# A change to a kernel

A Trainium2 kernel in raw Bass. Each change is traced through the code before it is run; then its result is given, and at the end why.

## The inputs

From the reference program:

~~~python
D_MODEL = 1024
BATCH = 1
SEQ = 256
DEPTH = 2
CHUNK = 64
NORM_EPS = 1e-6
ROPE_BASE = 10000.0
RET_HEADS = 4
RET_DK = 128
RET_DV = 128
RET_QK_W = RET_HEADS * RET_DK
RET_W = RET_HEADS * RET_DV
RET_GN_EPS = 1e-5
RWKV_HEAD = 64
RWKV_HEADS = 8
RWKV_W = RWKV_HEADS * RWKV_HEAD
RWKV_DECAY_LORA = 64
RWKV_AAA_LORA = 64
RWKV_GATE_LORA = 160
RWKV_GN_EPS = 64e-5
RWKV_SPLITS = (RWKV_W, 2 * RWKV_W, 3 * RWKV_W, 3 * RWKV_W + RWKV_DECAY_LORA, 3 * RWKV_W + RWKV_DECAY_LORA + RWKV_AAA_LORA)
RWKV_COLS = 3 * RWKV_W + RWKV_DECAY_LORA + RWKV_AAA_LORA + RWKV_GATE_LORA
MLA_HEADS = 8
MLA_Q_LORA = 256
MLA_KV_LORA = 128
MLA_NOPE = 64
MLA_ROPE = 32
MLA_V = 64
MLA_W = MLA_HEADS * MLA_V
Q_BLOCK = 128
N_BRANCH = 3
BRANCH_W = 512
IN_SIZES = (RET_QK_W, RET_QK_W, RET_W, RET_W, RWKV_COLS, MLA_Q_LORA, MLA_KV_LORA + MLA_ROPE, N_BRANCH * D_MODEL)
IN_SPLITS = tuple(np.cumsum(IN_SIZES)[:-1].tolist())
IN_COLS = sum(IN_SIZES)
D_FF = 2816
N_EXPERTS = 8
TOP_K = 2
~~~

The reference program's inputs, by name, type and shape:

~~~text
x: float32 [1, 256, 1024]
positions: int32 [1, 256]
attn_norm: float32 [2, 1024]
w_in: float32 [2, 1024, 7360]
rwkv_mu: float32 [2, 1824]
rwkv_w0: float32 [2, 512]
rwkv_w2: float32 [2, 64, 512]
rwkv_a0: float32 [2, 512]
rwkv_a2: float32 [2, 64, 512]
rwkv_g2: float32 [2, 160, 512]
rwkv_k_k: float32 [2, 512]
rwkv_k_a: float32 [2, 512]
rwkv_r_k: float32 [2, 8, 64]
rwkv_lnx_w: float32 [2, 512]
mla_q_norm: float32 [2, 256]
mla_w_qb: float32 [2, 256, 768]
mla_kv_norm: float32 [2, 128]
mla_w_kvb: float32 [2, 128, 1024]
w_branch: float32 [2, 3, 512, 1024]
w_o: float32 [2, 1024, 1024]
ffn_norm: float32 [2, 1024]
ffn_w_gate: float32 [1, 1024, 2816]
ffn_w_up: float32 [1, 1024, 2816]
ffn_w_down: float32 [1, 2816, 1024]
moe_router: float32 [1, 1024, 8]
moe_w_gate: float32 [1, 8, 1024, 3584]
moe_w_up: float32 [1, 8, 1024, 3584]
moe_w_down: float32 [1, 8, 3584, 1024]
final_norm: float32 [1024]
~~~

## The kernel

This version passes the check below. Parts that the changes do not touch are left out, as marked.

~~~python
import numpy as np
import concourse.bass as bass
from concourse import mybir
F32 = mybir.dt.float32
I32 = mybir.dt.int32
ALU = mybir.AluOpType
ACT = mybir.ActivationFunctionType
AX = mybir.AxisListType
P = 128
SEQ, D, DEPTH, CHUNK = 256, 1024, 2, 64
T = SEQ // P
KD = D // P
# ... lines 13 to 18 left out
DFF, NE, FE = 2816, 8, 3584
# ... lines 20 to 22 left out
BANKS = 8
SLOT = 4096
F32R = mybir.dt.float32r
HALF = SLOT // 2
# ... lines 27 to 30 left out
CAP = (64, 96)
GROUPS = (2, 3)
GROUP = 32
SEL = CAP[0] + CAP[1]
# ... lines 35 to 65 left out
    c["slots"] = np.tile(np.arange(1, max(CAP) + 1, dtype=np.float64), (P, 1))
    c["order"] = np.tile(np.array([1e6] + list(range(1, NE))), (P, 1))
    c["rank"] = np.tile(np.array([j // 2 if j % 2 else (NE // 2 - 1 + j // 2 if j else NE - 1) for j in range(NE)]), (P, 1))
    c["base"] = np.tile(np.array([SEL * (j // 2) + CAP[0] * (j % 2) - 1 for j in range(NE)]), (P, 1))
    c["caps"] = np.tile(np.array([CAP[j % 2] for j in range(NE)]), (P, 1))
# ... lines 71 to 73 left out
    c["experts"] = np.tile(np.arange(NE, dtype=np.float64), (P, 1))
# ... lines 75 to 80 left out
    return out, np.ascontiguousarray(np.concatenate([v.astype(np.float32) for v in c.values()], 1))
CONST_AT, CONST = constants()
# ... lines 83 to 87 left out
VEC_COLS = RWCOLS + 6 * W
# ... lines 89 to 108 left out
IN_PANELS = [(C_RWKV + 1536, LORA), (C_RWKV, 512), (C_RWKV + 512, 512), (C_RWKV + 1024, 512),
# ... lines 110 to 113 left out
    A, V = "act", "vec"
# ... lines 115 to 163 left out
JOBS = layer_jobs(0) + layer_jobs(1)
JOB_AT = {n: i for i, (n, _) in enumerate(JOBS)}
def place_jobs():
    bank_of, before, last = {}, {}, {b: -1 for b in range(BANKS)}
    for k, (name, _) in enumerate(JOBS):
# ... lines 169 to 175 stand in the diff
        last[b] = k
    return bank_of, before
BANK_OF, BEFORE = place_jobs()
PANELS = panels()
PAIRS = NE // 2
FURTHER = 6
# ... lines 182 to 196 stand in the diff
    if n >= SLOTS:
        return n - SLOTS + 1
    return max(m for m in range(2 * HALVES) if m % SLOTS == n) - 2 * HALVES + 1
class Own:
    def __init__(self, eng, name, step_sem, freed_sem):
        self.eng, self.name, self.step_sem, self.freed_sem = eng, name, step_sem, freed_sem
        self.count, self.last = {}, None
    def step(self, ins, sem=None):
        sem = sem or self.step_sem
        self.count[id(sem)] = self.count.get(id(sem), 0) + 1
        ins.then_inc(sem, 1)
        self.last = (sem, self.count[id(sem)])
# ... lines 209 to 212 left out
    def settle(self):
        self.eng.wait_ge(*self.last)
# ... lines 215 to 251 left out
        self.product_ready = new("product_ready")
        self.freed_act = new("freed_act")
        self.freed_vec = new("freed_vec")
# ... lines 255 to 286 left out
        self.merged_done = new("merged_done")
# ... lines 288 to 290 left out
        self.rwkv_done = new("rwkv_done")
        self.y_pairs_done = new("y_pairs_done")
        self.route_exp = new("route_exp")
# ... lines 294 to 296 left out
        self.sel_ready = new("sel_ready")
        self.ey_stored = new("ey_stored")
        self.place_ready = new("place_ready")
        self.index_ready = new("index_ready")
        self.back_loaded = new("back_loaded")
        self.pairs_ready = new("pairs_ready")
        self.half_done = new("half_done")
        self.gathered = new("gathered")
        self.act_xg_ready = new("act_xg_ready")
        self.vec_xg_ready = new("vec_xg_ready")
        self.silu_ready = new("silu_ready")
        self.glu_ready = new("glu_ready")
        self.turned = new("turned")
        self.eht_ready = new("eht_ready")
# ... lines 311 to 320 left out
def build(nc, x, positions, all_gains, w_in, rwkv_mu, rwkv_w0, rwkv_w2, rwkv_a0, rwkv_a2, rwkv_g2, rwkv_k_k,
# ... lines 322 to 332 left out
    gains = gain_cols[:, 0:DEPTH * 2 * KD].rearrange("p (l g c) -> p l g c", l=DEPTH, g=2)
# ... lines 334 to 336 left out
    stat = sb("stat", [P, 8, 16])
# ... lines 338 to 343 left out
    router = sb("router", [P, KD, NE])
# ... lines 345 to 357 left out
    E = at[0] + -(at[0] + VEC_COLS * 4) % even
    at[0] = E
    vec = sb("vec", [P, VEC_COLS])
# ... lines 361 to 430 left out
    NPAN = len(PANELS)
# ... lines 432 to 434 left out
    slots = [sb(f"slot{i}", [P, HALF], where=w) for i, w in enumerate(slot_at)]
    assert len(slots) == SLOTS
    xg = sb("xg", [P, KD, SEL], where=pr_at + 8192)
    sel = sb("sel", [P, T, SEL], where=pr_at + 8192 + KD * SEL * 4)
# ... lines 439 to 441 left out
    ehm = sb("ehm", [P, 2, 768], where=ehT_at + 10752)
    squares = sb("squares", [P, D], where=ehT_at)
    selT = sb("selT", [P, 3, SEQ], where=B + 40960)
    esg = sb("esg", [P, 768], where=E + 16384)
# ... lines 446 to 452 left out
    rt = tab("rt", [P, 16, T, NE])
    sel4 = tab("sel4", [P, T, 3 * P])
    spos = tab("spos", [P, T, ITEMS])
    comb = tab("comb", [P, T, ITEMS])
    onehot = tab("onehot", [P, NE, NE])
    pick = tab("pick", [P, T, NE, NE])
    pick2 = tab("pick2", [P, T, FURTHER, NE])
    dist = tab("dist", [P, FURTHER, NE])
    owns = tab("owns", [P, FURTHER, NE])
    left = tab("left", [P, FURTHER, NE])
    eight = tab("eight", [P, 16, NE])
    it_f = tab("it_f", [P, 16])
    place_f = tab("place_f", [P, 2, 2 * T])
    weight = tab("weight", [P, T])
    items = tab("items", [1, 16], I32)
    pairs_of = tab("pairs_of", [1, 4], I32)
# ... lines 469 to 473 left out
    def C(name, a=0, b=None):
        o, n = CONST_AT[name]
        return cst[:, o + a:o + (n if b is None else b)]
# ... lines 477 to 482 left out
    def each(ap, n=T):
        return ap.unsqueeze(1).to_broadcast([ap.shape[0], n, ap.shape[1]])
    def wide(ap, n):
        return ap.unsqueeze(len(ap.shape)).to_broadcast(list(ap.shape) + [n])
    psum = nc.alloc_psum_tensor("bank", [P, BANKS * 512], F32)
    banks = [psum[:, 512 * i:512 * i + 512] for i in range(BANKS)]
    TURN = 6 * 512
    s = Signals(nc)
    x_loaded = [nc.alloc_semaphore(f"x{t}_loaded") for t in range(T)]
    half_loaded = [nc.alloc_semaphore(f"half{i}_loaded") for i in range(SLOTS)]
# ... lines 493 to 495 left out
    FR = {e: freed_count(len(JOBS) - 1, e) for e in freed}
# ... lines 497 to 499 left out
    def read_out(eng, job):
        k = JOB_AT[job]
        eng.wait_ge(freed[JOBS[k][1]], freed_count(k, JOBS[k][1]))
    def used_up(n):
        kind, l, j, _ = PANELS[n]
        if kind == "ffn_down" and j < 5:
            return s.f_half_used, 12 + 2 * (j + 1)
        job = {"in": f"in{j}_1.{l}", "ffn_gate": f"fg{j}1.0", "ffn_up": f"fu{j}1.0", "ffn_down": "fd11.0",
               "lora": f"g1.{l}", "mla": f"mk11.{l}", "gate": f"gt{2 * j + 1}.{l}",
               "branch": f"br{j}11.{l}", "o": f"o{j}1.{l}"}[kind]
        return s.product_ready, JOB_AT[job] + 1
    FIRST_FFN = next(m for m, p in enumerate(PANELS) if p[0] == "ffn_gate")
    def ffn_half(q, ring=ring):
        width = FFN_COLS[q // 4] * 4 if q < 24 else FFN_COLS[(q - 24) // 2] // P * D // 2
# ... lines 514 to 516 left out
        width = IN_PANELS[q // 2][1] * KD // 2
# ... lines 518 to 530 left out
    def g_quarter_used(eng, l, n):
        if n % 4 == 3:
            eng.wait_ge(s.product_ready, JOB_AT[f"gt{n // 4 * 2 + 1}.{l}"] + 1)
# ... lines 534 to 541 left out
        return ring[:, m % RING, QUARTER * (n % 4):QUARTER * (n % 4) + QUARTER], m
    def done_halves(eng, pair, k, n):
# ... lines 544 to 554 stand in the diff
        eng.wait_ge(s.ey_stored, pair * 128 + (64 * k + 16))
# ... lines 556 to 563 left out
    @block.sync
# ... lines 565 to 571 stand in the diff
                sp.wait_ge(*used_up(n - RING))
            if n == PANELS.index(("gate", 0, 3, 1)):
                sp.dma_start(ey_rows[ALWAYS_STORED:EY_ROWS, :], zeros[:, :]).then_inc(s.ey_stored, 16)
            slot = ring[:, n % RING, :]
            sem = slot_loaded[n % RING]
            def cols(w, c0, width):
                k = w.shape[0] // P
                dst = slot[:, 0:k * width].rearrange("p (c n) -> p c n", c=k)
                sp.dma_start(dst, rows(w)[:, :, c0:c0 + width]).then_inc(sem, 16)
            if n < 2:
                c0, width = IN_PANELS[j]
                for part, loaded in ((slice(0, 4), s.early_loaded[n]), (slice(4, KD), sem)):
                    sp.dma_start(slot[:, part.start * width:part.stop * width].rearrange("p (c n) -> p c n", c=4),
                                 rows(w_in[l])[:, part, c0:c0 + width]).then_inc(loaded, 16)
# ... lines 586 to 596 left out
            elif kind == "mla":
                sp.dma_start(slot[:, 0:1536].rearrange("p (c n) -> p c n", c=2), rows(mla_w_qb[l])).then_inc(sem, 16)
                sp.dma_start(slot[:, 1536:2560], mla_w_kvb[l]).then_inc(sem, 16)
# ... lines 600 to 607 left out
            elif kind == "ffn_gate":
                cols(ffn_w_gate[0], 512 * j, FFN_COLS[j])
            elif kind == "ffn_up":
# ... lines 611 to 636 stand in the diff
                first_free(q)
            else:
                sp.wait_ge(s.half_done, q - SLOTS + 1)
            half(slice(0, 1), 0, q)
        sp.wait_ge(s.pairs_ready, 1)
        sp.wait_ge(s.items_ready, 1)
        sp_last = sp.value_load(pairs_of[0:1, 0:1], min_val=PAIRS - 1, max_val=ITEMS // 2 - 1)
        def item_halves(e, pair, k):
            for q in range(HALVES):
                sp.wait_ge(s.half_done, pair * (2 * HALVES) + freed_by(HALVES * k + q))
                half(bass.ds(e, 1), k, q)
                if q == 15:
                    rows_, groups = CAP[1 - k], GROUPS[1 - k]
                    sp.wait_ge(s.ey_ready, pair * 2 + (k + 1))
# ... lines 651 to 668 left out
    def _(pool):
# ... lines 670 to 673 left out
        own = Own(pool, "pool", s.pool_step, None)
# ... lines 675 to 685 left out
        for l in range(DEPTH):
# ... lines 687 to 729 left out
            for n in range(6):
                pool.wait_ge(s.k_hi_ready, 8 * l + n + 1)
                G.tensor_tensor(k_quarter(l, n, ring_lo)[0], k_quarter(l, n)[0], k_hi[n][:].bitcast(F32),
                                ALU.subtract).then_inc(s.k_lo_ready, 1)
        read_out(pool, "o11.1")
# ... lines 735 to 741 stand in the diff
        chosen = place_f[:, 0, :]
        placed = place_f[:, 1, :]
# ... lines 744 to 752 left out
    def _(act):
        own = Own(act, "act", s.act_step, s.freed_act)
        A = nc.scalar
# ... lines 756 to 761 left out
        def copy_out(job, dst, cols=None, rows_=P, scale=1.0):
# ... lines 763 to 770 left out
        for l in range(DEPTH):
# ... lines 772 to 1025 left out
            if l == 0:
                for q in range(2, 36):
# ... lines 1028 to 1044 left out
                    if q % 4 == 1 and 9 <= q <= 29:
                        j = (q - 9) // 4
                        k = FFN_COLS[j] // P
                        for t in range(T):
                            b = product(act, f"hT{j}{t}.0")
                            own.step(A.activation(hmT_hi[:, 4 * j:4 * j + k, t * P:(t + 1) * P],
                                                  b[:, 0:k * P].rearrange("p (c n) -> p c n", c=k), ACT.Copy),
# ... lines 1052 to 1080 stand in the diff
                    for g in (0, 2):
                        A.activation(ey[:, 256 * g:256 * g + 256], banks[3 + g][:, 0:256], ACT.Copy)\
                            .then_inc(s.act_last_ready, 1)
                else:
                    acc = psum[:, 1536:3072].rearrange("p (g n) -> p g n", g=3) if k else \
# ... lines 1086 to 1094 stand in the diff
                act.wait_ge(s.h_added, 2 * t + u + 1)
                part = t, slice(512 * u, 512 * u + 512)
# ... lines 1097 to 1101 left out
    def _(pe):
        M, TR = nc.tensor.matmul, nc.tensor.transpose
# ... lines 1104 to 1136 left out
        def project(job, lhs, slot, k, width, t, c0=0, row=None):
# ... lines 1138 to 1149 left out
        def keep_on(dst, n):
            for _ in range(n):
                M(dst[:, 0:128], ident, ident, start=True, stop=True)
# ... lines 1153 to 1559 left out
            def second_rows():
                read_out(pe, f"o11.{l}")
                for u in range(2):
                    transpose_rows(f"fT1{u}.{l}", h, 1, u, blocks=l == 1)
# ... lines 1564 to 1566 left out
                def turn(j):
                    k = FFN_COLS[j] // P
                    for t in range(T):
                        read_out(pe, f"fu{j}{t}.0")
                        b = bank(f"hT{j}{t}.0")
                        for c in range(k):
                            ins = TR(b[:, c * P:(c + 1) * P], hm[:, j % 2, t, c * P:(c + 1) * P], ident)
                        done(ins)
# ... lines 1575 to 1628 left out
                            ins.then_inc(s.f_half_used, 1)
# ... lines 1630 to 1674 stand in the diff
            pe.wait_ge(s.eht_ready, pair * 8 + (4 * k + r + 1))
            for g in range(GROUPS[k]):
                part = psum[:, TURN + width * g:TURN + width * g + width].rearrange("p (q n k) -> p n q k", q=4, k=GROUP)
                for n in range(width // P):
# ... lines 1679 to 1692 stand in the diff
                        pe.wait_ge(s.ey_ready, pair * 2 + (k + 1))
# ... lines 1694 to 1717 stand in the diff
                    if j == 3:
                        turn(pair, k, 3)
                    half(q)
                    w = slots[(HALVES * k + q) % SLOTS][:].rearrange("p (c q n) -> p c q n", c=2, q=4)
                    for c in range(2):
                        x = 2 * j + c
                        if x % 8 == 0:
                            pe.wait_ge(s.eht_ready, pair * 8 + (4 * k + x // 8 + 2))
                        for i in range(GROUPS[k]):
                            o = 1536 * k + 256 * (k + 1) * i
                            for p in range(4):
# ... lines 1729 to 1747 stand in the diff
                if t == 0:
# ... lines 1749 to 1755 left out
    def _(dve):
        own = Own(dve, "vec", s.vec_step, s.freed_vec)
        V = nc.vector
        step, settle, free = own.step, own.settle, own.free
        def tt(out_, a, b, op):
            return V.tensor_tensor(out_, a, b, op)
# ... lines 1762 to 2214 left out
        R = lambda i: rt[:, i, :, :]
# ... lines 2216 to 2226 left out
        step(tt(equal, equal, lower, ALU.mult))
        settle()
# ... lines 2229 to 2234 stand in the diff
        settle()
# ... lines 2236 to 2242 left out
        e8 = lambda i: eight[:, i, :]
        square = lambda a: a.unsqueeze(1).to_broadcast([P, NE, NE])
        by_tile = lambda a: a.unsqueeze(1).to_broadcast([P, T] + list(a.shape[1:]))
        by_item = lambda a, n: a.unsqueeze(2).to_broadcast([P, T, n, NE])
        stt = V.scalar_tensor_tensor
        ts = V.tensor_scalar
        def select(k, row):
# ... lines 2250 to 2260 stand in the diff
        settle()
        step(tt(pick[:, 0], square(e8(1)), wide(e8(1), NE), ALU.is_gt))
# ... lines 2263 to 2271 left out
        column = lambda a, i: a[:].rearrange("p t i -> p (t i)")[:, i]
# ... lines 2273 to 2288 left out
        for i in (1, 2):
            settle()
            step(stt(out=it_f[:, 0:1], in0=it_f[:, 4:5], scalar=2.0 * i + 0.5, in1=it_f[:, 0:1], op0=ALU.is_gt,
                     op1=ALU.add))
# ... lines 2293 to 2304 stand in the diff
        step(ts(e8(8), e8(4), -0.5, None, ALU.add))
        settle()
# ... lines 2307 to 2319 left out
        step(V.reduce_sum(ids[:, NE:ITEMS], left[:], AX.X))
        settle()
# ... lines 2322 to 2406 stand in the diff
                dve.wait_ge(s.back_loaded, 16 * 2 * T)
            if n == T:
# ... lines 2409 to 2411 left out
        def last_item(pair):
            for t in range(T):
                at_ = bass.ds(pair * 2 + (ITEMS * t + 1), 1)
                V.tensor_copy(weight[:, t:t + 1], column(comb, at_))
                ins = ts(sel4[:, t, :].rearrange("p (g q k) -> p g q k", g=3, q=4),
# ... lines 2417 to 2446 stand in the diff
        V.tensor_copy(ey[:, 256:512], banks[4][:, 0:256]).then_inc(s.vec_last_ready, 1)
        for t in range(T):
# ... lines 2449 to 2458 left out
        for t in range(T):
            norm_factor(4, t)
            settle()
            for u in range(2):
                cols = slice(512 * u, 512 * u + 512)
# ... lines 2464 to 2469 left out
def gain_columns(attn_norm, ffn_norm, mla_q_norm, mla_kv_norm):
    cols = []
    for l in range(DEPTH):
        cols.append(attn_norm[l].reshape(P, KD))
        cols.append(ffn_norm[l].reshape(P, KD) if l == 0 else ffn_norm[l].reshape(KD, P).T)
    for l in range(DEPTH):
# ... lines 2476 to 2488 stand in the diff
    import concourse.bacc as bacc
    from concourse.bass_utils import run_bass_kernel_spmd
    nc = bacc.Bacc("TRN2", target_bir_lowering=False, num_devices=1)
    arrays, args = {}, []
    for name in _INS:
# ... lines 2494 to 2500 left out
        args.append(nc.dram_tensor(f"{name}_dram", a.shape, mybir.dt.from_np(a.dtype), kind="ExternalInput").ap())
    arrays["const_dram"] = CONST
    args.append(nc.dram_tensor("const_dram", CONST.shape, F32, kind="ExternalInput").ap())
    arrays["zeros_dram"] = np.zeros((EY_ROWS - ALWAYS_STORED, D), np.float32)
    args.append(nc.dram_tensor("zeros_dram", (EY_ROWS - ALWAYS_STORED, D), F32, kind="ExternalInput").ap())
    args.append(nc.dram_tensor("out_dram", (1, SEQ, D), F32, kind="ExternalOutput").ap())
# ... lines 2507 to 2509 left out
~~~

## The check

Each version is built for the chip and then run in the instruction-level simulator with its race detector on. The run must end, and the outputs must be finite and agree with the reference within bounds. A version can fail by a data race, a semaphore race, a deadlock, NaN or inf, wrong values, a read of memory that it has not written, or a refusal by the build. The simulator fills memory that was never written with NaN and refuses most reads of bytes that still belong to an earlier tile.

## Change 1, to the kernel above

~~~diff
--- before.py
+++ after.py
@@ -169,7 +169,7 @@
         base, l = name.split(".")
         first, middle, final = (JOB_AT[f"{n}.{l}"] for n in ("mT00", "gt5", "gt11"))
         own = 4 if k <= middle else 2
-        allowed = range(6) if base in ("rank", "count") else range(BANKS - own, BANKS) if base in ("br001", "br201") or base.startswith("gt") else \
+        allowed = (5,) if base == "count" else range(5) if base == "rank" else range(BANKS - own, BANKS) if base in ("br001", "br201") or base.startswith("gt") else \
             range(BANKS - own) if first - 4 <= k <= final else range(BANKS)
         b = min(allowed, key=lambda i: last[i])
         bank_of[name], before[name] = b, last[b]
@@ -182,15 +182,15 @@
 ITEMS = NE + FURTHER
 HALVES = 42
 SLOTS = 18
+EARLY = 2
 ROUNDS = 4
+STRAIGHT = 2
 LAST_LOADED = 2 * HALVES - SLOTS
 ZERO_ROW = SEL * ITEMS // 2
 EY_ROWS = ZERO_ROW + 32
 ALWAYS_STORED = SEL * (PAIRS - 1) + CAP[0]
-def round_of(q):
-    return min(q // 8, 3)
-def glu_end(r, g):
-    return 8 * r + 4 * g + 4 if r < 3 else 24 + 2 * g + 2
+def round_end(r):
+    return 8 * r + 8 if r < 3 else 28
 def freed_count(k, eng):
     return sum(e == eng for _, e in JOBS[:k + 1])
 def freed_by(n):
@@ -544,11 +544,14 @@
         eng.wait_ge(s.half_done, pair * (2 * HALVES) + (HALVES * k + n))
     def glu_bank(k, r):
         return 1536 * ((k + r) % 2)
+    def by_group(a, r):
+        return a if r < 3 else a.rearrange("p (g n) -> p g n", n=P)
     def glu_cols(k, r):
-        width = GROUPS[k] * (256 if r < 3 else 128)
-        at_ = glu_bank(k, r)
-        up = at_ + (GROUPS[k] * 256 if r < 3 else 512)
-        return psum[:, at_:at_ + width], psum[:, up:up + width], width
+        at_, width = glu_bank(k, r), GROUPS[k] * 256
+        if r < 3:
+            return psum[:, at_:at_ + width], psum[:, at_ + width:at_ + 2 * width], width
+        both = psum[:, at_:at_ + width].rearrange("p (g u n) -> p g u n", u=2, n=P)
+        return both[:, :, 0, :], both[:, :, 1, :], width // 2
     def glus(eng, pair, n):
         eng.wait_ge(s.glu_ready, pair * 8 + (n + 1))
     def ey_free(eng, pair, k):
@@ -565,7 +568,30 @@
     def _(sp):
         sp.dma_start(cst[:, 0:P], const[:, 0:P]).then_inc(s.ident_loaded, 16)
         sp.dma_start(h[:, 0, :], x[0, 0:P, :]).then_inc(x_loaded[0], 16)
+        def half(e, k, q):
+            i = (HALVES * k + q) % SLOTS
+            sp.dma_start(slots[i][:], moe_halves[e, q:q + 1].rearrange("o q (p n) -> p (o q n)", p=P))\
+                .then_inc(half_loaded[i], 16)
+        def first_free(q):
+            if q == 0:
+                sp.wait_ge(s.product_ready, JOB_AT["Y11.1"] + 1)
+            elif q == 1:
+                sp.wait_ge(s.rwkv_done, 2 * T)
+            elif q == 2:
+                sp.wait_ge(s.product_ready, JOB_AT["br111.1"] + 1)
+            elif q == 8:
+                sp.wait_ge(s.merged_done, 2 * 2 * T)
+            elif q == 11:
+                read_out(sp, "gT11.1")
+            elif q in (12, 14):
+                sp.wait_ge(*used_up(NPAN - 2 + (q - 12) // 2))
+            elif q == 17:
+                sp.wait_ge(s.product_ready, JOB_AT["router.1"] + 1)
         for n, (kind, l, j, _) in enumerate(PANELS):
+            if n == NPAN - 1:
+                for q in range(EARLY):
+                    first_free(q)
+                    half(slice(0, 1), 0, q)
             if n == RING:
                 sp.dma_start(cst[:, P:], const[:, P:]).then_inc(s.const_loaded, 16)
             if n >= RING:
@@ -611,26 +637,7 @@
                 cols(ffn_w_up[0], 512 * j, FFN_COLS[j])
             else:
                 cols(ffn_w_down[0, 512 * j:512 * j + FFN_COLS[j], :], 0, D)
-        def half(e, k, q):
-            i = (HALVES * k + q) % SLOTS
-            sp.dma_start(slots[i][:], moe_halves[e, q:q + 1].rearrange("o q (p n) -> p (o q n)", p=P))\
-                .then_inc(half_loaded[i], 16)
-        def first_free(q):
-            if q == 0:
-                sp.wait_ge(s.product_ready, JOB_AT["Y11.1"] + 1)
-            elif q == 1:
-                sp.wait_ge(s.rwkv_done, 2 * T)
-            elif q == 2:
-                sp.wait_ge(s.product_ready, JOB_AT["br111.1"] + 1)
-            elif q == 8:
-                sp.wait_ge(s.merged_done, 2 * 2 * T)
-            elif q == 11:
-                read_out(sp, "gT11.1")
-            elif q in (12, 14):
-                sp.wait_ge(*used_up(NPAN - 2 + (q - 12) // 2))
-            elif q == 17:
-                sp.wait_ge(s.product_ready, JOB_AT["router.1"] + 1)
-        for q in range(HALVES):
+        for q in range(EARLY, HALVES):
             if q == SLOTS:
                 sp.wait_ge(s.ey_stored, 16)
             if q < SLOTS:
@@ -735,7 +742,7 @@
         pool.dma_start(fgain[:], final_norm.partition_broadcast(P)).then_inc(s.fgain_loaded, 16)
         pool.wait_ge(s.pairs_ready, 1)
         last_pair = pool.value_load(pairs_of[0:1, 0:1], min_val=PAIRS - 1, max_val=ITEMS // 2 - 1)
-        pool.wait_ge(s.gathered, last_pair * 4 + 4)
+        pool.wait_ge(s.gathered, last_pair * 3 + 4)
         pool.wait_ge(s.half_done, last_pair * (2 * HALVES) + (LAST_LOADED + 2))
         pool.wait_ge(s.place_ready, 1)
         pool.wait_ge(s.ey_stored, last_pair * 128 + (64 + 16))
@@ -1052,29 +1059,34 @@
                                      s.f_x_hi_ready)
         act.wait_ge(s.route_diff, 1)
         own.step(A.activation(stat[:, 6, 0:2], stat[:, 6, 0:2], ACT.Exp), s.route_exp)
-        def gathered_out(k, first, n):
-            act.wait_ge(s.gathered, first + (2 * n + 1))
+        def gathered_out(k):
+            act.wait_ge(s.gathered, 2 * k + 1)
             o = CAP[0] * k
+            for c in range(4):
+                A.activation(xg[:, c, o:o + CAP[k]], psum[:, TURN + P * c:TURN + P * c + CAP[k]], ACT.Copy,
+                             scale=gains[:, 1, 1, c:c + 1]).then_inc(s.act_xg_ready, 1)
+        def pair_out(pair):
+            act.wait_ge(s.gathered, pair * 3 + 5)
             for c in range(3):
-                A.activation(xg[:, c, o:o + CAP[k]], psum[:, TURN + CAP[k] * c:TURN + CAP[k] * c + CAP[k]], ACT.Copy,
+                A.activation(xg[:, c, :], psum[:, SEL * c:SEL * c + SEL], ACT.Copy,
                              scale=gains[:, 1, 1, c:c + 1]).then_inc(s.act_xg_ready, 1)
         A.activation(den[:, 0, 0:1], C("ident", 0, 1), ACT.Silu).then_inc(s.ey_ready, 1)
-        gathered_out(0, 0, 0)
-        act.wait_ge(s.pairs_ready, 1)
-        last_pair = act.value_load(pairs_of[0:1, 0:1], min_val=PAIRS - 1, max_val=ITEMS // 2 - 1)
-        def turn_of_two(pair, last):
+        gathered_out(0)
+        def turn_of_two(pair, first, last):
             for k in range(2):
                 for r in range(ROUNDS):
                     gate_, _, width = glu_cols(k, r)
-                    done_halves(act, pair, k, glu_end(r, 1))
+                    done_halves(act, pair, k, round_end(r))
                     glus(act, pair, 4 * k + r)
-                    A.activation(esg[:, 0:width], gate_, ACT.Silu).then_inc(s.silu_ready, 1)
+                    A.activation(by_group(esg[:, 0:width], r), gate_, ACT.Silu).then_inc(s.silu_ready, 1)
                 if k and last:
                     act.wait_ge(s.sel_turned, 1)
                     A.activation(selT[:].rearrange("p g n -> p (g n)"), psum[:, 0:3 * SEQ], ACT.Copy)\
                         .then_inc(s.selT_ready, 1)
-                else:
-                    gathered_out(1 - k, pair * 4, k + 1)
+                elif k:
+                    pair_out(pair)
+                elif first:
+                    gathered_out(1)
                 done_halves(act, pair, k, HALVES)
                 ey_free(act, pair, k)
                 if k and last:
@@ -1086,9 +1098,12 @@
                         psum[:, 0:512].rearrange("p (g n) -> p g n", g=2)
                     A.activation(ey[:, 0:256 * GROUPS[k]].rearrange("p (g n) -> p g n", n=256), acc[:, :, 0:256], ACT.Copy)\
                         .then_inc(s.ey_ready, 1)
-        with act.Fori(0, last_pair) as pair:
-            turn_of_two(pair, False)
-        turn_of_two(last_pair, True)
+        turn_of_two(0, True, False)
+        act.wait_ge(s.pairs_ready, 1)
+        last_pair = act.value_load(pairs_of[0:1, 0:1], min_val=PAIRS - 1, max_val=ITEMS // 2 - 1)
+        with act.Fori(1, last_pair) as pair:
+            turn_of_two(pair, False, False)
+        turn_of_two(last_pair, False, True)
         A.activation(den[:, 0, 0:1], C("ident", 0, 1), ACT.Sqrt)
         for t in range(T):
             for u in range(2):
@@ -1630,45 +1645,52 @@
         pe.wait_ge(s.router_loaded, 16)
         b = bank("router.1")
         for t in range(T):
-            if t:
-                second_rows()
             for c in range(KD):
+                if t == 0 and c == 4:
+                    second_rows()
                 if c % 4 == 0:
                     read_out(pe, f"fT{t}{c // 4}.1")
                 ins = M(b[:, NE * t:NE * t + NE], hnT[:, c, t * P:(t + 1) * P], router[:, c, :], start=c == 0,
                         stop=c == KD - 1)
         done(ins)
         b = bank("rank.1")
-        keep_on(b, 6)
+        keep_on(b, 4)
         pe.wait_ge(s.mask_ready, 1)
         m0, m1_ = rt[:, 8, 0, :], rt[:, 8, 1, :]
         M(b[:, 0:NE], C("upto"), m0, start=True, stop=True)
         M(b[:, NE:2 * NE], C("ones"), m0, start=True, stop=False)
         done(M(b[:, NE:2 * NE], C("upto"), m1_, start=False, stop=True))
+        pe.wait_ge(s.freed_act, FR["act"])
+        pe.wait_ge(s.freed_vec, FR["vec"] - 2)
+        keep_on(next(banks[i] for i in range(5) if i != BANK_OF["rank.1"]), 2)
+        def gather(k):
+            width = 128 if k == 0 else CAP[1]
+            for c in range(KD):
+                to = TURN + P * c
+                for t in range(T):
+                    ins = M(psum[:, to:to + width], h[:, t, c * P:c * P + P],
+                            sel[:, t, CAP[0] * k:CAP[0] * k + width], start=t == 0, stop=t == T - 1)
+                if c % 4 == 3:
+                    ins.then_inc(s.gathered, 1)
+        def gather_pair():
+            for c in range(KD):
+                to = 512 * (c // 3) + SEL * (c % 3)
+                for t in range(T):
+                    ins = M(psum[:, to:to + SEL], h[:, t, c * P:c * P + P], sel[:, t, :], start=t == 0, stop=t == T - 1)
+                if c in (2, 5, 7):
+                    ins.then_inc(s.gathered, 1)
+        pe.wait_ge(s.sel_ready, 1)
+        gather(0)
         b = bank("count.1")
         M(b[:, 0:NE], C("ones"), m0, start=True, stop=False)
         done(M(b[:, 0:NE], C("ones"), m1_, start=False, stop=True))
-        pe.wait_ge(s.freed_act, FR["act"])
-        pe.wait_ge(s.freed_vec, FR["vec"] - 2)
-        keep_on(next(banks[i] for i in range(6) if i not in (BANK_OF["rank.1"], BANK_OF["count.1"])), 4)
-        assert all(BANK_OF[n] < 6 for n in ("rank.1", "count.1"))
-        def gather(k):
-            for c in range(KD):
-                to = TURN + (CAP[k] * c if c < 3 else 512 + CAP[k] * (c - 3))
-                for t in range(T):
-                    ins = M(psum[:, to:to + CAP[k]], h[:, t, c * P:c * P + P],
-                            sel[:, t, CAP[0] * k:CAP[0] * k + CAP[k]], start=t == 0, stop=t == T - 1)
-                if c in (2, 7):
-                    ins.then_inc(s.gathered, 1)
-        pe.wait_ge(s.sel_ready, 1)
-        gather(0)
-        pe.wait_ge(s.pairs_ready, 1)
-        last_pair = pe.value_load(pairs_of[0:1, 0:1], min_val=PAIRS - 1, max_val=ITEMS // 2 - 1)
-        def gathered_tokens(x, pair, k):
-            if x < 3:
-                pe.wait_ge(s.act_xg_ready, pair * 6 + (3 * k + x + 1))
-            elif x == 3:
-                pe.wait_ge(s.vec_xg_ready, pair * 2 + (k + 1))
+        def gathered_tokens(pair, k):
+            if pair is None:
+                pe.wait_ge(s.act_xg_ready, 4 * (k + 1))
+                pe.wait_ge(s.vec_xg_ready, k + 1)
+            elif k == 0:
+                pe.wait_ge(s.act_xg_ready, pair * 3 + 8)
+                pe.wait_ge(s.vec_xg_ready, pair * 2 + 2)
         def turn(pair, k, r):
             width = 256 if r < 3 else P
             glus(pe, pair, 4 * k + r + 1)
@@ -1679,14 +1701,13 @@
                     at_ = width * g + P * n
                     ins = TR(part[:, n], ehm[:, r % 2, at_:at_ + P], ident)
             ins.then_inc(s.turned, 1)
-        def turn_of_two(pair, last):
+        def turn_of_two(pair, first, last):
             for k in range(2):
                 def half(q):
                     n, i = divmod(HALVES * k + q, SLOTS)
                     pe.wait_ge(half_loaded[i], pair * (16 * len(range(i, 2 * HALVES, SLOTS))) + 16 * (n + 1))
                 for r in range(ROUNDS):
-                    chunks_, width = (2, 256) if r < 3 else (4, P)
-                    starts = (glu_bank(k, r), glu_bank(k, r) + (256 * GROUPS[k] if r < 3 else 512))
+                    starts = (glu_bank(k, r), glu_bank(k, r) + 256 * GROUPS[k])[:1 if r == 3 else 2]
                     if r == 0 and k:
                         glus(pe, pair, 4)
                     elif r == 1:
@@ -1694,24 +1715,24 @@
                     elif r > 1:
                         glus(pe, pair, 4 * k + r - 1)
                     for g, base in enumerate(starts):
-                        for m in range(KD // chunks_):
-                            q = 8 * r + KD // chunks_ * g + m
+                        for m in range(KD // 2):
+                            q = 8 * r + 4 * g + m
                             half(q)
-                            w = slots[(HALVES * k + q) % SLOTS][:].rearrange("p (c q n) -> p c q n", c=chunks_, q=4)
-                            for c in range(chunks_):
-                                x = chunks_ * m + c
-                                if r == g == 0:
-                                    gathered_tokens(x, pair, k)
+                            w = slots[(HALVES * k + q) % SLOTS][:].rearrange("p (c q n) -> p c q n", c=2, q=4)
+                            for c in range(2):
+                                x = 2 * m + c
+                                if r == g == x == 0:
+                                    gathered_tokens(None if first else pair, k)
                                 for i in range(GROUPS[k]):
                                     o = CAP[0] * k + GROUP * i
-                                    to = base + width * i
+                                    to = base + 256 * i
                                     for p in range(4):
-                                        ins = M(psum[GROUP * p:GROUP * p + GROUP, to:to + width], xg[:, x, o:o + GROUP],
+                                        ins = M(psum[GROUP * p:GROUP * p + GROUP, to:to + 256], xg[:, x, o:o + GROUP],
                                                 w[:, c, p, :], start=x == 0 and to % 512 == 0, stop=x == KD - 1,
                                                 skip_group_check=True)
                             ins.then_inc(s.half_done, 1)
-                        if r and not g:
-                            turn(pair, k, r - 1)
+                            if g == 0 and (r in (1, 2) and m == 3 or r == 3 and m == 1):
+                                turn(pair, k, r - 1)
                 glus(pe, pair, 4 * k + 3)
                 for j in range(14):
                     q = 28 + j
@@ -1729,19 +1750,26 @@
                                 ins = M(psum[GROUP * p:GROUP * p + GROUP, o:o + 256], ehT[:, x, GROUP * i:GROUP * i + GROUP],
                                         w[:, c, p, :], start=x == 0 and o % 512 == 0, stop=x == 27, skip_group_check=True)
                     ins.then_inc(s.half_done, 1)
-                    if j == 5 and not (k and last):
-                        pe.wait_ge(s.eht_ready, pair * 8 + (4 * k + 5))
-                        pe.wait_ge(s.sel_ready, pair * 2 + (k + 2))
-                        gather(1 - k)
+                    if j == 5 and k == 0 and first:
+                        pe.wait_ge(s.eht_ready, 5)
+                        pe.wait_ge(s.sel_ready, 2)
+                        gather(1)
+                    if j == 5 and k and not last:
+                        pe.wait_ge(s.sel_ready, pair + 3)
+                        gather_pair()
                     if j == 5 and k and last:
                         pe.wait_ge(s.last_sel_ready, 1)
                         for g in range(3):
                             for t in range(T):
                                 ins = TR(psum[:, SEQ * g + P * t:SEQ * g + P * t + P], sel4[:, t, P * g:P * g + P], ident)
                         ins.then_inc(s.sel_turned, 1)
-        with nc.Fori(0, last_pair, engines=bass.OrderedEngineSet([pe.engine]), hint_back_edge=True) as pair:
-            turn_of_two(pair, False)
-        turn_of_two(last_pair, True)
+        for pair in range(STRAIGHT):
+            turn_of_two(pair, pair == 0, False)
+        pe.wait_ge(s.pairs_ready, 1)
+        last_pair = pe.value_load(pairs_of[0:1, 0:1], min_val=PAIRS - 1, max_val=ITEMS // 2 - 1)
+        with nc.Fori(STRAIGHT, last_pair, engines=bass.OrderedEngineSet([pe.engine]), hint_back_edge=True) as pair:
+            turn_of_two(pair, False, False)
+        turn_of_two(last_pair, False, True)
         pe.wait_ge(s.selT_ready, 1)
         for t in range(T):
             for g in range(3):
@@ -2229,6 +2257,8 @@
         step(V.reduce_sum(R(4), compared.rearrange("p t e a f -> p t e (a f)"), AX.X))
         settle()
         step(V.tensor_scalar(R(8), R(4), 1.5, None, ALU.is_lt), s.mask_ready)
+        for t in range(T):
+            step(V.tensor_scalar(sel[:, t, CAP[0]:P], C("slots", 0, P - CAP[0]), 0.0, None, ALU.mult))
         top = stat[:, 7, :].rearrange("p (a t) -> p a t", t=T)
         for i in range(2):
             step(V.tensor_scalar(R(2 + i), R(4), float(i), None, ALU.is_equal))
@@ -2250,11 +2280,22 @@
             for t in range(T):
                 ins = ts(sel[:, t, CAP[0] * k:CAP[0] * k + CAP[k]], C("slots", 0, CAP[k]), row(t), factor(3, t),
                          ALU.is_equal, ALU.mult)
-            ins.then_inc(s.sel_ready, 1)
+            return ins
         b = product(dve, "rank.1")
         free(tt(R(5), b[:, 0:T * NE].rearrange("p (t e) -> p t e", t=T), R(8), ALU.mult), "rank.1")
         settle()
-        select(0, lambda t: rt[:, 5, t, 0:1])
+        select(0, lambda t: rt[:, 5, t, 0:1]).then_inc(s.sel_ready, 1)
+        def gathered_out(k):
+            dve.wait_ge(s.gathered, 2 * k + 2)
+            o = CAP[0] * k
+            tt(xg[:, 4:KD, o:o + CAP[k]], banks[7].rearrange("p (c n) -> p c n", c=4)[:, :, 0:CAP[k]],
+               wide(gains[:, 1, 1, 4:KD], CAP[k]), ALU.mult).then_inc(s.vec_xg_ready, 1)
+        def pair_out(pair):
+            for u, (c0, n) in enumerate(((3, 3), (6, 2))):
+                dve.wait_ge(s.gathered, pair * 3 + (6 + u))
+                tt(xg[:, c0:c0 + n, :], banks[1 + u][:, 0:n * SEL].rearrange("p (c n) -> p c n", c=n),
+                   wide(gains[:, 1, 1, c0:c0 + n], SEL), ALU.mult).then_inc(s.vec_xg_ready, 1)
+        gathered_out(0)
         b = product(dve, "count.1")
         step(stt(out=e8(1), in0=b[:, 0:NE], scalar=8.0, in1=C("order"), op0=ALU.mult, op1=ALU.subtract))
         free(V.tensor_copy(e8(0), b[:, 0:NE]), "count.1")
@@ -2293,12 +2334,6 @@
         settle()
         step(V.tensor_copy(pairs_of[0:1, 0:1], it_f[0:1, 0:1]), s.pairs_ready)
         step(ts(it_f[:, 1:2], it_f[:, 0:1], 2.0, 1.0, ALU.mult, ALU.add))
-        def gathered_out(k, first, n):
-            dve.wait_ge(s.gathered, first + (2 * n + 2))
-            o = CAP[0] * k
-            tt(xg[:, 3:KD, o:o + CAP[k]], banks[7][:, 0:5 * CAP[k]].rearrange("p (c n) -> p c n", c=5),
-               wide(gains[:, 1, 1, 3:KD], CAP[k]), ALU.mult).then_inc(s.vec_xg_ready, 1)
-        gathered_out(0, 0, 0)
         V.tensor_copy(it_f[:, 5:6], C("ident", 0, 1)).then_inc(s.glu_ready, 1)
         V.tensor_copy(it_f[:, 6:7], C("ident", 0, 1)).then_inc(s.eht_ready, 1)
         step(tt(pick[:, 0], C("earlier").rearrange("p (e f) -> p e f", e=NE), square(e8(4)), ALU.mult))
@@ -2322,85 +2357,87 @@
         step(V.tensor_copy(items[0:1, 0:ITEMS], ids[0:1, 0:ITEMS]), s.items_ready)
         own_tokens = spos[:, :, 0:NE]
         later = spos[:, :, NE:ITEMS]
-        step(stt(out=left[:], in0=dist[:], scalar=64.0, in1=each(C("caps"), FURTHER), op0=ALU.mult, op1=ALU.add))
-        settle()
-        step(tt(pick2[:], by_item(own_tokens, FURTHER), by_tile(left[:]), ALU.subtract))
-        settle()
-        step(tt(pick2[:], pick2[:], by_tile(owns[:]), ALU.mult))
-        settle()
-        step(V.reduce_sum(later, pick2[:], AX.X))
-        settle()
-        step(ts(comb[:, :, NE:ITEMS], later, 64.5, None, ALU.is_lt))
-        settle()
-        step(tt(later, later, comb[:, :, NE:ITEMS], ALU.mult))
-        dve.wait_ge(s.route_exp, 1)
-        step(ts(stat[:, 6, 2:4], stat[:, 6, 0:2], 1.0, None, ALU.add))
-        settle()
-        step(V.reciprocal(stat[:, 6, 2:4], stat[:, 6, 2:4]))
-        settle()
-        step(tt(stat[:, 6, 0:2], stat[:, 6, 0:2], stat[:, 6, 2:4], ALU.mult))
-        settle()
-        step(tt(R(2), R(2), wide(stat[:, 6, 2:4], NE), ALU.mult))
-        step(tt(R(3), R(3), wide(stat[:, 6, 0:2], NE), ALU.mult))
-        settle()
-        step(tt(R(1), R(2), R(3), ALU.add))
-        settle()
-        step(tt(pick[:], by_tile(onehot[:]), by_item(R(1), NE), ALU.mult))
-        settle()
-        step(V.reduce_sum(comb[:, :, 0:NE], pick[:], AX.X))
-        settle()
-        step(tt(pick2[:], by_tile(owns[:]), by_item(comb[:, :, 0:NE], FURTHER), ALU.mult))
-        settle()
-        step(V.reduce_sum(comb[:, :, NE:ITEMS], pick2[:], AX.X))
-        step(tt(R(9), own_tokens, each(C("caps")), ALU.subtract))
-        step(tt(R(15), own_tokens, each(C("base")), ALU.add))
-        settle()
-        step(ts(R(10), R(9), 0.5, None, ALU.is_gt))
-        step(ts(R(11), R(9), 64.5, None, ALU.is_gt))
-        settle()
-        step(stt(out=R(11), in0=R(9), scalar=128.5, in1=R(11), op0=ALU.is_gt, op1=ALU.add))
-        settle()
-        step(tt(R(12), R(11), each(e8(7)), ALU.add))
-        step(stt(out=R(14), in0=R(11), scalar=-64.0, in1=R(9), op0=ALU.mult, op1=ALU.add))
-        settle()
-        step(ts(R(13), R(12), 1.5, None, ALU.is_gt))
-        step(stt(out=R(14), in0=R(12), scalar=float(CAP[0]), in1=R(14), op0=ALU.mult, op1=ALU.add))
-        settle()
-        step(stt(out=R(13), in0=R(12), scalar=3.5, in1=R(13), op0=ALU.is_gt, op1=ALU.add))
-        step(ts(R(14), R(14), float(SEL * NE // 2 - 1), None, ALU.add))
-        settle()
-        step(stt(out=R(14), in0=R(13), scalar=float(SEL - 2 * CAP[0]), in1=R(14), op0=ALU.mult, op1=ALU.add))
-        step(ts(R(12), R(12), float(NE), None, ALU.add))
-        settle()
-        step(tt(R(14), R(14), R(15), ALU.subtract))
-        step(tt(R(12), R(12), each(C("experts")), ALU.subtract))
-        settle()
-        step(tt(R(14), R(14), R(10), ALU.mult))
-        step(tt(R(12), R(12), R(10), ALU.mult))
-        settle()
-        step(tt(R(15), R(15), R(14), ALU.add))
-        step(tt(R(12), R(12), each(C("experts")), ALU.add))
-        settle()
-        step(ts(R(12), R(12), it_f[:, 1:2], None, ALU.is_equal))
-        step(ts(R(15), R(15), -float(ZERO_ROW), None, ALU.add))
-        settle()
-        step(ts(R(12), R(12), -1.0, 1.0, ALU.mult, ALU.add))
-        settle()
-        step(tt(R(15), R(15), R(12), ALU.mult))
-        settle()
-        step(ts(R(15), R(15), float(ZERO_ROW), None, ALU.add))
-        for i in range(2):
-            step(ts(R(13), R(4), float(i), None, ALU.is_equal))
-            settle()
-            step(tt(pick[:], by_tile(onehot[:]), by_item(R(13), NE), ALU.mult))
-            settle()
-            step(V.reduce_sum(R(14), pick[:], AX.X))
-            settle()
-            step(tt(R(14), R(14), R(15), ALU.mult))
-            settle()
-            step(V.reduce_sum(place_f[:, 0, T * i:T * i + T], R(14), AX.X), s.place_ready if i else None)
-        settle()
-        last_pair = dve.value_load(pairs_of[0:1, 0:1], min_val=PAIRS - 1, max_val=ITEMS // 2 - 1)
+        def further_places():
+            step(stt(out=left[:], in0=dist[:], scalar=64.0, in1=each(C("caps"), FURTHER), op0=ALU.mult, op1=ALU.add))
+            settle()
+            step(tt(pick2[:], by_item(own_tokens, FURTHER), by_tile(left[:]), ALU.subtract))
+            settle()
+            step(tt(pick2[:], pick2[:], by_tile(owns[:]), ALU.mult))
+            settle()
+            step(V.reduce_sum(later, pick2[:], AX.X))
+            settle()
+            step(ts(comb[:, :, NE:ITEMS], later, 64.5, None, ALU.is_lt))
+            settle()
+            step(tt(later, later, comb[:, :, NE:ITEMS], ALU.mult))
+        def shares():
+            dve.wait_ge(s.route_exp, 1)
+            step(ts(stat[:, 6, 2:4], stat[:, 6, 0:2], 1.0, None, ALU.add))
+            settle()
+            step(V.reciprocal(stat[:, 6, 2:4], stat[:, 6, 2:4]))
+            settle()
+            step(tt(stat[:, 6, 0:2], stat[:, 6, 0:2], stat[:, 6, 2:4], ALU.mult))
+            settle()
+            step(tt(R(2), R(2), wide(stat[:, 6, 2:4], NE), ALU.mult))
+            step(tt(R(3), R(3), wide(stat[:, 6, 0:2], NE), ALU.mult))
+            settle()
+            step(tt(R(1), R(2), R(3), ALU.add))
+            settle()
+            step(tt(pick[:], by_tile(onehot[:]), by_item(R(1), NE), ALU.mult))
+            settle()
+            step(V.reduce_sum(comb[:, :, 0:NE], pick[:], AX.X))
+            settle()
+            step(tt(pick2[:], by_tile(owns[:]), by_item(comb[:, :, 0:NE], FURTHER), ALU.mult))
+            settle()
+            step(V.reduce_sum(comb[:, :, NE:ITEMS], pick2[:], AX.X))
+        def places():
+            step(tt(R(9), own_tokens, each(C("caps")), ALU.subtract))
+            step(tt(R(15), own_tokens, each(C("base")), ALU.add))
+            settle()
+            step(ts(R(10), R(9), 0.5, None, ALU.is_gt))
+            step(ts(R(11), R(9), 64.5, None, ALU.is_gt))
+            settle()
+            step(stt(out=R(11), in0=R(9), scalar=128.5, in1=R(11), op0=ALU.is_gt, op1=ALU.add))
+            settle()
+            step(tt(R(12), R(11), each(e8(7)), ALU.add))
+            step(stt(out=R(14), in0=R(11), scalar=-64.0, in1=R(9), op0=ALU.mult, op1=ALU.add))
+            settle()
+            step(ts(R(13), R(12), 1.5, None, ALU.is_gt))
+            step(stt(out=R(14), in0=R(12), scalar=float(CAP[0]), in1=R(14), op0=ALU.mult, op1=ALU.add))
+            settle()
+            step(stt(out=R(13), in0=R(12), scalar=3.5, in1=R(13), op0=ALU.is_gt, op1=ALU.add))
+            step(ts(R(14), R(14), float(SEL * NE // 2 - 1), None, ALU.add))
+            settle()
+            step(stt(out=R(14), in0=R(13), scalar=float(SEL - 2 * CAP[0]), in1=R(14), op0=ALU.mult, op1=ALU.add))
+            step(ts(R(12), R(12), float(NE), None, ALU.add))
+            settle()
+            step(tt(R(14), R(14), R(15), ALU.subtract))
+            step(tt(R(12), R(12), each(C("experts")), ALU.subtract))
+            settle()
+            step(tt(R(14), R(14), R(10), ALU.mult))
+            step(tt(R(12), R(12), R(10), ALU.mult))
+            settle()
+            step(tt(R(15), R(15), R(14), ALU.add))
+            step(tt(R(12), R(12), each(C("experts")), ALU.add))
+            settle()
+        def places_of_two():
+            step(ts(R(12), R(12), it_f[:, 1:2], None, ALU.is_equal))
+            step(ts(R(15), R(15), -float(ZERO_ROW), None, ALU.add))
+            settle()
+            step(ts(R(12), R(12), -1.0, 1.0, ALU.mult, ALU.add))
+            settle()
+            step(tt(R(15), R(15), R(12), ALU.mult))
+            settle()
+            step(ts(R(15), R(15), float(ZERO_ROW), None, ALU.add))
+            for i in range(2):
+                step(ts(R(13), R(4), float(i), None, ALU.is_equal))
+                settle()
+                step(tt(pick[:], by_tile(onehot[:]), by_item(R(13), NE), ALU.mult))
+                settle()
+                step(V.reduce_sum(R(14), pick[:], AX.X))
+                settle()
+                step(tt(R(14), R(14), R(15), ALU.mult))
+                settle()
+                step(V.reduce_sum(place_f[:, 0, T * i:T * i + T], R(14), AX.X), s.place_ready if i else None)
         def add_back(n):
             j, t = divmod(n, T)
             if n == 0:
@@ -2417,30 +2454,48 @@
                          C("slots").rearrange("p (g k) -> p g k", g=3).unsqueeze(2)
                          .to_broadcast([P, 3, 4, GROUP]), column(spos, at_), None, ALU.is_equal)
             ins.then_inc(s.last_sel_ready, 1)
-        def turn_of_two(pair, last):
+        def turn_of_two(pair, first, last):
             for k in range(2):
                 for r in range(ROUNDS):
                     _, up, width = glu_cols(k, r)
                     dve.wait_ge(s.silu_ready, pair * 8 + (4 * k + r + 1))
-                    tt(ehm[:, r % 2, 0:width], up, esg[:, 0:width], ALU.mult).then_inc(s.glu_ready, 1)
+                    tt(by_group(ehm[:, r % 2, 0:width], r), up, by_group(esg[:, 0:width], r), ALU.mult).then_inc(s.glu_ready, 1)
                     if r == 1 and k and last:
                         last_item(pair)
-                    elif r == 1:
-                        select(1 - k, lambda t: column(spos, bass.ds(pair * 2 + (k + 1 + ITEMS * t), 1)))
+                    elif r == 1 and k:
+                        for n in range(2):
+                            ins = select(n, lambda t: column(spos, bass.ds(pair * 2 + (n + 2 + ITEMS * t), 1)))
+                        ins.then_inc(s.sel_ready, 1)
+                    elif r == 1 and first:
+                        select(1, lambda t: spos[:, t, 1:2]).then_inc(s.sel_ready, 1)
                     dve.wait_ge(s.turned, pair * 8 + (4 * k + r + 1))
                     n = 8 if r < 3 else 4
                     tokens = GROUP * GROUPS[k]
                     V.tensor_copy(ehT[:, 8 * r:8 * r + n, 0:tokens].rearrange("p c (g k) -> p g c k", k=GROUP),
                                   psum[:, TURN:TURN + n * tokens].rearrange("p (g c k) -> p g c k", c=n, k=GROUP))\
                         .then_inc(s.eht_ready, 1)
+                    if first and k == 0:
+                        if r == 0:
+                            further_places()
+                        elif r == 1:
+                            shares()
+                        elif r == 2:
+                            places()
+                        else:
+                            places_of_two()
                 if k and last:
                     for n in range(2 * T):
                         add_back(n)
-                else:
-                    gathered_out(1 - k, pair * 4, k + 1)
-        with dve.Fori(0, last_pair) as pair:
-            turn_of_two(pair, False)
-        turn_of_two(last_pair, True)
+                elif k:
+                    pair_out(pair)
+                elif first:
+                    gathered_out(1)
+        turn_of_two(0, True, False)
+        settle()
+        last_pair = dve.value_load(pairs_of[0:1, 0:1], min_val=PAIRS - 1, max_val=ITEMS // 2 - 1)
+        with dve.Fori(1, last_pair) as pair:
+            turn_of_two(pair, False, False)
+        turn_of_two(last_pair, False, True)
         done_halves(dve, last_pair, 1, HALVES)
         ey_free(dve, last_pair, 1)
         settle()
@@ -2476,13 +2531,15 @@
         cols += [mla_q_norm[l].reshape(P, 2), mla_kv_norm[l].reshape(P, 1)]
     return np.ascontiguousarray(np.concatenate(cols, 1))
 def expert_halves(gate, up, down):
-    def of(w, c0, cols, chunks_):
-        w = w[:, :, c0:c0 + cols].reshape(NE, KD // chunks_, chunks_, P, cols)
-        return w.transpose(0, 1, 3, 2, 4).reshape(NE, KD // chunks_, P * HALF)
+    def of(w, c0):
+        w = w[:, :, c0:c0 + 1024].reshape(NE, KD // 2, 2, P, 1024)
+        return w.transpose(0, 1, 3, 2, 4).reshape(NE, KD // 2, P * HALF)
     parts = []
-    for r in range(ROUNDS):
+    for r in range(ROUNDS - 1):
         for w in (gate, up):
-            parts.append(of(w, 1024 * r, 1024 if r < 3 else 512, 2 if r < 3 else 4))
+            parts.append(of(w, 1024 * r))
+    both = np.stack([w[:, :, 3072:].reshape(NE, D, 4, P) for w in (gate, up)], 3)
+    parts.append(of(both.reshape(NE, D, 1024), 0))
     parts.append(down.reshape(NE, 14, 2, P, D).transpose(0, 1, 3, 2, 4).reshape(NE, 14, P * HALF))
     return np.ascontiguousarray(np.concatenate(parts, 1))
 def kernel(**inputs):
~~~

### Trace

1. The hunks in order.
 - `place_jobs`: "count" goes to bank 5 only, "rank" to banks 0-4.
 - Constants: `EARLY`, `STRAIGHT`, `round_end` = 8, 16, 24, 28.
 - `glu_cols`/`by_group`: round 3 interleaves gate and up per group in one PSUM span.
 - SP: expert halves 0 and 1 are issued before panel NPAN-1.
 - Pool: `gathered` target becomes `last_pair * 3 + 4`.
 - ACT: `gathered_out` takes four chunks, new `pair_out`, pair 0 peeled.
 - PE: `second_rows` moved, count after `gather(0)`, `gather_pair`, new token waits, one span in round 3, pairs 0 and 1 peeled.
 - DVE: zeros in `sel`, `gathered_out` before count, table work moved into pair 0, new select schedule.
 - Host: `expert_halves` packs round 3 as gate|up.

2. Banks of rank and count. `TURN` = 3072, so `gather(0)` fills banks 6 and 7 (3072+896+128 = 4096). Before it come `pe.wait_ge(s.freed_act, FR["act"])` and `freed_vec, FR["vec"] - 2`; rank and count are both DVE jobs, so every other job has been read. `keep_on` avoids rank's bank within 0-4. Could the first gate matmul hit rank's bank while DVE reads it? `sel_ready` comes from a select after `free(..., "rank.1")` and `settle()`, so no. Count sits in bank 5. Item k=0 uses banks 0,1 and 3,4; bank 5 is first reused at k=1, r=0 (1536..3071). There `glus(pe, 0, 4)` needs `glu_ready` >= 5, and DVE reads count before its first `glu_ready` increment. Closed.

3. `gather(0)` streams `sel[:, t, 0:128]`. Who writes columns 64..127? The new `step(... sel[:, t, CAP[0]:P] ... 0.0 ... mult)`, reading 64 of the 96 slots constants; later settles precede `sel_ready`. Could `select(1)` overwrite them under PE's read? DVE first passes `gathered_out(0)`, waiting for `gathered` >= 2, the last matmul. The prior use of `sel`'s bytes is partly in lines left out; the zeroing follows router's product, whose PE work precedes the rank matmuls anyway.

4. `gathered` by hand. `gather(0)`: c=3 gives 1, c=7 gives 2. `gather(1)`: 3, 4. Each `gather_pair`: +3. ACT waits 1, 3, then `pair*3+5` (5, 8); DVE waits 2, 4, then 6, 7 for pair 0. With last_pair = 3 the total is 4+9 = 13, and Pool waits 3*3+4 = 13. Bank 6 is complete at c=3 while PE goes on in bank 7; `gather_pair` puts c 0-2 in bank 0 (480 columns), 3-5 in bank 1, 6-7 in bank 2, each released when full. Readers never share a bank with the writer, as the Trainium skill's PSUM page demands in its collision rule.

5. Token readiness. `act_xg_ready`: 4, 8, then +3 per pair; PE waits 4, 8, then for pair 1 `3+8` = 11, pair 3 17 = 8+9. `vec_xg_ready`: 1, 2, then +2; pair 1 waits 4, pair 3 waits 8. All are exact. These waits also protect banks 6,7 and 0-2 before the next overwrite. For pair >= 1 at k=1 no wait is needed, since both items were gathered together.

6. `sel_ready`: 1 by `select(0)`, 2 by `select(1)`, then one per pair at k=1, r=1. PE waits 1, 2, and `pair + 3` = 3 for pair 0. Items selected for pair p are 2p+2 and 2p+3, those of pair p+1. In pair 0, `spos[:, t, 1:2]` is the column the old index gave. Overwriting `sel` at k=1 follows `gathered` 4 or the preceding `pair_out`. Closed.

7. `gather_pair` at j=5, k=1 writes banks 0-2. Round 3 of k=1 lies at `glu_bank(1,3)` = 0, columns 0..767. Is it read? At j=3, `turn(pair, k, 3)` waits `glu_ready` >= pair*8+9, which follows both ACT and DVE reads. The down sums are in banks 3,4,5. Item k=0's down output in bank 0 was released by `ey_ready` before k=1, r=1. `gather(1)` at k=0, j=5 writes `TURN` after `eht_ready` >= 5, the initial 1 plus four. `xg` is rewritten only after later PE matmuls complete, so its old readers are done. Closed.

8. Round 3 layout. `np.stack(..., 3)` gives (NE, D, 4, 2, 128): column q*256 + u*128 + n. PE takes `w[:, c, p, :]`, 256 wide, into `to = base + 256*i`; `both[:, :, 0, :]` is gate, index 1 is up. Product width is 2*128 or 3*128 in (g n), as `turn` reads with width P. Halves: 3*8+4+14 = 42, and q runs 24..27, then 28..41. Each half has 2*1024 = 2048 = HALF elements per partition.

9. `has_written` bits. `start` is set when `to % 512 == 0`. In k=1, r<3, `to` is `glu_bank(k, r)` plus 0, 256, 512 for gate and plus 768, 1024, 1280 for up; the one at 768 finds bits cleared by the start at 512. Round 3 uses 0, 256, 512. Each start touches one quadrant, and every p issues its own. By the PSUM page's quadrant rule this accumulates correctly.

10. Early turn in round 3. After m=1, `turn(pair,k,2)` waits `glu_ready` pair*8+4k+4, which needs halves up to 24 of that item, already issued. It also waits `eht_ready` for the earlier copy. No cycle. `esg` and `ehm` remain guarded by `glus` and `turned`.

11. DVE table work inside pair 0. `further_places` runs after r=0, `shares` after r=1, `places` and `places_of_two` after r=2,3. Columns 8 and up of `spos` are first used by the select for pair 4. `route_exp` is incremented by ACT before its `gathered_out(0)`. `place_ready` is awaited by Pool only near the end. Settles inside each block are the old ones, and `places` ends in `settle()`. Do the tables overlap `ehm`, `ehT` or `esg`? `tab` is left out, but `spos` and `comb`, in the same sequence, must survive the expert loop too.

12. Loops. `min_val` is 3, so ACT and DVE run 0, 1..2, last, and PE runs 0, 1, then `Fori(2, 3)`, then last: the same pairs. SP streams item 0 without needing `pairs_of`, and count and the item table are issued on PE and DVE before pair 0 consumes item 1. No circular wait.

13. `second_rows` at c=4, t=0. It waits `o11.1`, transposes into its own banks and signals before router's single `done`; the completion order of jobs fT10, fT11, router is unchanged. `read_out` of fT01 now comes after, and its reader needs nothing from PE in between.

14. `EARLY`. Before panel NPAN-1, SP waits for Y11.1 and `rwkv_done` 2*T. `used_up(NPAN - 2 + ...)` places the last two panels at the end, apparently the "o" ones; the RWKV products come before them, so there is no visible cycle. Slots 0 and 1 keep their own release waits. What is lost is the implied `used_up(NPAN-1-RING)` wait; `slot_at` is left out, so whether slot 0 or 1 leaned on it stays undetermined.

15. Weighing: every printed count, bank and layout closes. The riskiest new PSUM access is `gather_pair` into banks 0-2, closed by the `glu_ready` wait in `turn(pair, k, 3)` at j=3 and the token waits before the next pair. The residual risk is the early slot loads and the hidden placements, a data race if anything. The forecast is a pass.

Verdict before the run: it passes the check (chance of passing: 80 in 100).

### Result

The version passed the check.

## Why change 1 passed

A near version deadlocked:

~~~text
DeadlockException: Deadlock detected!
simulate(): machine quiescent with 54 timeline(s) still parked — deadlock:
  core 0 I-1566: parked on SemWait { wait: SyncWait { sync_type: semaphore, id: 203, ant_name: Some("fin_ready"), wait_mode: sem_ge_imm, wait_value: Some(1), wait_reg: None }, receive_overhead_ns: 0 }
  core 0 I-15886: parked on SemWait { wait: SyncWait { sync_type: semaphore, id: 199, ant_name: Some("vec_last_ready"), wait_mode: sem_ge_imm, wait_value: Some(1), wait_reg: None }, receive_overhead_ns: 29 }
[cut]
~~~

From that version to this one:

~~~diff
--- before.py
+++ after.py
@@ -743,5 +743,5 @@
         pool.wait_ge(s.pairs_ready, 1)
         last_pair = pool.value_load(pairs_of[0:1, 0:1], min_val=PAIRS - 1, max_val=ITEMS // 2 - 1)
-        pool.wait_ge(s.gathered, last_pair * 4 + 4)
+        pool.wait_ge(s.gathered, last_pair * 3 + 4)
         pool.wait_ge(s.half_done, last_pair * (2 * HALVES) + (LAST_LOADED + 2))
         pool.wait_ge(s.place_ready, 1)
@@ -2476,5 +2476,12 @@
                         .then_inc(s.eht_ready, 1)
                     if first and k == 0:
-                        (further_places, shares, places, places_of_two)[r]()
+                        if r == 0:
+                            further_places()
+                        elif r == 1:
+                            shares()
+                        elif r == 2:
+                            places()
+                        else:
+                            places_of_two()
                 if k and last:
                     for n in range(2 * T):
~~~

The easiest place to break was Pool's threshold on `s.gathered`, a count made by PE in other code. `gather(0)` and `gather(1)` each increment at `c % 4 == 3`, giving 4. `gather_pair()` increments at `c in (2, 5, 7)` and runs once in each pair before the last, giving 3 * last_pair. The final count is therefore 3 * last_pair + 4, exactly what `pool.wait_ge(s.gathered, last_pair * 3 + 4)` asks: 13 when last_pair is 3, its `min_val`.

The near version kept `last_pair * 4 + 4`, which asks 16 of those 13. The gap equals last_pair, so no allowed value can meet it. Pool never reaches its later work. DVE's `dve.wait_ge(s.back_loaded, 16 * 2 * T)` stands inside the last pair, ahead of the copy that increments `vec_last_ready`. The message shows waits parked on `vec_last_ready` and `fin_ready`; Pool's own wait is not in the printed part of the message. It is still the root, because this threshold is the only difference with an effect and the version with the reachable value passed. That Pool's later work raises `back_loaded` is inferred, since those lines are left out. The other differing lines call the same four functions for the same Python integers `r`, so they change nothing.

The rule comes from the code: a wait is met only if the increments reach its value. Before the change each pair before the last made 4 increments, two gathers of 2, and the first gather and the last pair's one gather made the other 4, so the old factor matched.

The trace in hindsight. The forecast was right. Step 4 decided it: it recounted 4, then 3 per pair, and matched 13 with Pool's threshold, the one place where the near version hangs. The bank spans, the `act_xg_ready` values 11 and 17 and the 42 halves recount correctly. Steps 3, 11, 13 and 14 rested partly on left-out lines: the earlier users of `sel`'s bytes, the `tab` placements, the bodies of the transposes, and `slot_at`. The pass settles for the simulator that the early loads of slots 0 and 1 race with nothing there and that the hidden placements do not clash; no run on a chip is shown.

To carry over. When a change alters how many increments one loop trip makes on a semaphore, recount the total and every waiter's per-trip factor, including waits on engines whose code otherwise stays as it was.
